# A change to a kernel

A Trainium2 kernel in raw Bass. Each change is traced through the code before it is run; then its result is given, and at the end why.

## The inputs

From the reference program:

~~~python
D_MODEL = 1024
BATCH = 1
SEQ = 512
DEPTH = 1
HEAD_DIM = 64
A_Q_HEADS = 6
A_KV_HEADS = 2
A_GROUPS = A_Q_HEADS // A_KV_HEADS
B_Q_HEADS = 6
B_KV_HEADS = 2
B_GROUPS = B_Q_HEADS // B_KV_HEADS
M_HEADS = 4
N_MEM = 256
GRID_W = 64
Q_BLOCK = 128
WINDOW = 128
ROPE_THETA = 10000.0
N_BRANCHES = 3
N_EXPERTS = 32
TOP_K = 4
D_EXPERT = D_MODEL
SWIGLU_ALPHA = 1.702
SWIGLU_LIMIT = 7.0
MOE_BLOCK = 128
EPS = 1e-6
A_Q = A_Q_HEADS * HEAD_DIM
A_KV = A_KV_HEADS * HEAD_DIM
B_Q = B_Q_HEADS * HEAD_DIM
B_KV = B_KV_HEADS * HEAD_DIM
M_Q = M_HEADS * HEAD_DIM
GATE_W = N_BRANCHES * D_MODEL
IN_WIDTH = A_Q + 2 * A_KV + B_Q + 2 * B_KV + M_Q + GATE_W
kernel_name = "hybrid_gated_gqa_window_memory_moe_encoder"
_drawn_inputs = setup_inputs
def setup_inputs(seed: int = 0) -> dict:
    key = jax.random.key(seed)
    ks = jax.random.split(key, 24)
    f32 = jnp.float32
    w = lambda k, shape, fan_in: jax.random.normal(k, shape, f32) * fan_in ** -0.5
    gain = lambda k, shape: 1.0 + 0.02 * jax.random.normal(k, shape, f32)
    small = lambda k, shape, sc: sc * jax.random.normal(k, shape, f32)
    L = DEPTH
    return {
        "x": jax.random.normal(ks[0], (BATCH, SEQ, D_MODEL), f32),
        "mem": jax.random.normal(ks[1], (BATCH, N_MEM, D_MODEL), f32),
        "norm_mix": gain(ks[2], (L, D_MODEL)),
        "w_in": w(ks[3], (L, D_MODEL, IN_WIDTH), D_MODEL),
        "q_norm_a": gain(ks[4], (L, HEAD_DIM)),
        "k_norm_a": gain(ks[5], (L, HEAD_DIM)),
        "sink_b": small(ks[6], (L, B_Q_HEADS), 0.5),
        "norm_mem": gain(ks[7], (L, D_MODEL)),
        "w_mem_kv": w(ks[8], (L, D_MODEL, 2 * M_Q), D_MODEL),
        "w_branch_a": w(ks[9], (L, A_Q, D_MODEL), A_Q),
        "w_branch_b": w(ks[10], (L, B_Q, D_MODEL), B_Q),
        "w_branch_m": w(ks[11], (L, M_Q, D_MODEL), M_Q),
        "w_out": w(ks[12], (L, D_MODEL, D_MODEL), D_MODEL),
        "norm_ffn": gain(ks[13], (L, D_MODEL)),
        "w_router": w(ks[14], (L, D_MODEL, N_EXPERTS), D_MODEL),
        "b_router": small(ks[15], (L, N_EXPERTS), 0.01),
        "w_gate_up": w(ks[16], (L, N_EXPERTS, D_MODEL, 2 * D_EXPERT), D_MODEL),
        "b_gate_up": small(ks[17], (L, N_EXPERTS, 2 * D_EXPERT), 0.02),
        "w_down": w(ks[18], (L, N_EXPERTS, D_EXPERT, D_MODEL), D_EXPERT),
        "b_down": small(ks[19], (L, N_EXPERTS, D_MODEL), 0.02),
        "norm_final": gain(ks[20], (D_MODEL,)),
    }
def setup_inputs(seed=0):
    import zlib
    import numpy as np
    out = dict(_drawn_inputs(seed))
    spreads = {}
    factors = {'norm_mix': 3.018,
     'q_norm_a': 6.422,
     'k_norm_a': 7.023,
     'sink_b': 61.576,
     'norm_mem': 5.471,
     'b_gate_up': 18.361,
     'b_down': 21.312,
     'norm_final': 8.678,
     'norm_ffn': 4.428,
     'b_router': 6.634}
    for name, (base, spread) in spreads.items():
        noise = np.random.default_rng([zlib.crc32(name.encode()), seed]).standard_normal(out[name].shape)
        drawn = base * np.exp(spread * noise) if base else spread * noise
        out[name] = __import__('jax').numpy.asarray(drawn.astype(out[name].dtype))
    for name, factor in factors.items():
        out[name] = (out[name] * factor).astype(out[name].dtype)
    return out
~~~

## The kernel

This version passes the check below. Parts that the changes do not touch are left out, as marked.

~~~python
from contextlib import ExitStack
import numpy as np
import concourse.bass as bass
from concourse import mybir
ALU = mybir.AluOpType
ACT = mybir.ActivationFunctionType
AX_X = mybir.AxisListType.X
F32 = mybir.dt.float32
F32R = mybir.dt.float32r
BF16 = mybir.dt.bfloat16
I32 = mybir.dt.int32
U32 = mybir.dt.uint32
P = 128
D = 1024
SEQ = 512
TB = SEQ // P
KD = D // P
N_MEM = 256
MB = N_MEM // P
HD = 64
N_Q = 6
GROUPS = 3
M_HEADS = 4
GRID_W = 64
EPS = 1e-6
SCALE = HD ** -0.5
MASKED = -1e30
N_EXP = 32
TOP_K = 4
ALPHA = 1.702
LIMIT = 7.0
SLOTS = 96
MAX_JOBS = (SEQ * TOP_K + N_EXP * (SLOTS - 1)) // SLOTS + 1
MOST_BLOCKS = -(-SEQ // SLOTS)
MIN_PAIRS = SEQ * TOP_K // SLOTS // 2
NJ = MAX_JOBS + MAX_JOBS % 2 + 1
CHOICES = TB * TOP_K
LIMIT_SIG = LIMIT * ALPHA
QA, KA, VA = 0, 384, 512
QB, KB, VB = 640, 1024, 1152
QM, GATES = 1280, 1536
COLS = 512
UNIT = KD * COLS
W_ROPE = 4 * TB * HD
def constants():
    pos = np.arange(SEQ, dtype=np.int32)
    def cos_sin(p, d):
        inv = np.float32(10000.0) ** (-np.arange(0, d, 2, dtype=np.float32) / np.float32(d))
        ang = p.astype(np.float32)[:, None] * inv[None, :].astype(np.float32)
        c, s = np.cos(ang), np.sin(ang)
        return np.concatenate([c, c], 1), np.concatenate([-s, s], 1)
# ... lines 52 to 58 left out
    for t in range(TB):
        cols[:, t] = t * P + p
    cols[:, 4] = SEQ + p + 1
    cols[:, 6] = p
    cols[:, 7] = 1.0
    before = (p[:, None] < p[None, :]).astype(np.float32)
    counter = np.broadcast_to(p[None, :].astype(np.float32), (P, P))
    mask_prev = np.where(p[None, :] >= p[:, None], 0.0, MASKED)
    mask_next = np.where(p[None, :] <= p[:, None], 0.0, MASKED)
    fixed = np.concatenate([np.eye(P), counter, cols, before, mask_prev, mask_next], 1)
    return np.ascontiguousarray(fixed.astype(np.float32)), np.ascontiguousarray(rope.astype(np.float32))
class Tally:
    def __init__(self, eng, sem, start=0):
        self.eng, self.sem, self.n = eng, sem, start
    def inc(self, ins):
        ins.then_inc(self.sem, 1)
        self.n += 1
    def link(self, ins):
        self.inc(ins)
        self.eng.wait_ge(self.sem, self.n)
def encoder_kernel(nc, x, mem, norm_mix, w_in, q_norm_a, k_norm_a, sink_b, norm_mem, w_mem_kv,
# ... lines 80 to 82 left out
    with ctx:
        KIB = 1024
        base = -(-nc.sbuf_base // 32) * 32
        ctx.enter_context(nc.sbuf_tensor("whole_sbuf", [P, (nc.sbuf_usable_end - base - 64) // 4], F32))
        def sb(name, shape, dt, at):
            return nc.alloc_sbuf_tensor_at(name, shape, dt, offset=base + at)
        def sem(name):
            return ctx.enter_context(nc.semaphore(name))
# ... lines 91 to 99 left out
        probs = sb("probs", [P, TB, COLS], F32, 120 * KIB)
        y_hi = sb("y_hi", [P, KD, SEQ], F32R, 96 * KIB)
        y_lo = sb("y_lo", [P, KD, SEQ], F32R, 112 * KIB)
        h_hi = sb("h_hi", [P, KD, SEQ], F32R, 128 * KIB)
        h_lo = sb("h_lo", [P, KD, SEQ], F32R, 144 * KIB)
        mem_hi = sb("mem_hi", [P, KD, N_MEM], F32R, 160 * KIB)
        mem_lo = sb("mem_lo", [P, KD, N_MEM], F32R, 168 * KIB)
        y_t = sb("y_t", [P, KD, SEQ], F32, 160 * KIB)
        kv_mem = sb("kv_mem", [P, MB, COLS], F32, 166 * KIB)
        merged = sb("merged", [P, TB, D], F32, 160 * KIB)
        h2 = sb("h2", [P, TB, D], F32, 160 * KIB)
        bias_f = sb("bias_f", [96, 3 * D], F32, 176 * KIB)
        q_t = sb("q_t", [P, N_Q, SEQ], F32, 176 * KIB)
        k_t = sb("k_t", [P, SEQ], F32, 188 * KIB)
        probs_t = sb("probs_t", [P, TB, SEQ], F32, 190 * KIB)
        rope_sb = sb("rope_sb", [P, 2, TB, HD], F32, 190 * KIB)
        rope_cos = sb("rope_cos", [P, 512], F32, 194 * KIB)
# ... lines 117 to 126 left out
        def small(name, shape, dt):
            nonlocal at
            t = sb(name, shape, dt, at)
            size = int(np.prod(shape[1:])) * (2 if dt == BF16 else 4)
            at += -(-size // 32) * 32
            return t
# ... lines 133 to 160 left out
        before = small("before", [P, P], F32)
# ... lines 162 to 192 left out
        A_AT = (96, 104, 64, 72, 80, 88, 32, 40, 48, 56, 144, 152)
# ... lines 194 to 197 left out
        xt_lo = sb("xt_lo", [P, KD, SLOTS], F32R, 163 * KIB)
        xg = [sb(f"xg{i}", [SLOTS, D], F32, (166 + 4 * i) * KIB) for i in range(2)]
        at_hi = sb("at_hi", [P, KD, SLOTS], F32R, 174 * KIB)
        at_lo = sb("at_lo", [P, KD, SLOTS], F32R, 177 * KIB)
        sg_sb = sb("sg_sb", [SLOTS, D], F32, 180 * KIB)
        act_sb = sb("act_sb", [SLOTS, D], F32, 184 * KIB)
        y_sb = sb("y_sb", [SLOTS, D], F32, 188 * KIB)
        at = 192 * KIB
        job_table = small("job_table", [1, 2, 64], I32)
# ... lines 207 to 213 left out
        no_rows = small("no_rows", [SLOTS, 1], I32)
        gather_row = small("gather_row", [SLOTS, 2], I32)
        sum_row = small("sum_row", [SLOTS, 2], I32)
        job_hot_b = small("job_hot_b", [96, NJ], BF16)
# ... lines 218 to 224 left out
        ps = ctx.enter_context(nc.psum_tensor("ps", [P, 8, 512], F32))
        h2_rows = nc.dram_tensor("h2_rows", (SEQ + SLOTS, D), F32).ap()
        x_rows = nc.dram_tensor("x_rows", (SEQ + SLOTS, D), F32).ap()
# ... lines 228 to 261 left out
        qk_low = sem("qk_low")
        qk_high = sem("qk_high")
        score_ps = sem("score_ps")
        max_ready = sem("max_ready")
        exp_done = sem("exp_done")
        sink_done = sem("sink_done")
        probs_ready = sem("probs_ready")
        pt_ps = sem("pt_ps")
        pt_done = sem("pt_done")
        y_ps = sem("y_ps")
        y_done = sem("y_done")
        y_hi_done = sem("y_hi_done")
        y_lo_done = sem("y_lo_done")
        gate_done = sem("gate_done")
        gated_done = sem("gated_done")
        merge_done = sem("merge_done")
        mt_ps = sem("mt_ps")
        m_hi_done = sem("m_hi_done")
        m_lo_done = sem("m_lo_done")
        x2_done = sem("x2_done")
        sq2_done = sem("sq2_done")
        ms2_ready = sem("ms2_ready")
        rt2_ready = sem("rt2_ready")
        h2_done = sem("h2_done")
        h2t_ps = sem("h2t_ps")
        h2t_a = sem("h2t_a")
        h2t_d = sem("h2t_d")
        lt_ps = sem("lt_ps")
        lt_sb = sem("lt_sb")
        lg_ps = sem("lg_ps")
        rows_out = sem("rows_out")
        top_ready = sem("top_ready")
        top_exp = sem("top_exp")
        chosen_ready = sem("chosen_ready")
        place_ps = sem("place_ps")
        blocks_ready = sem("blocks_ready")
        blocks_ps = sem("blocks_ps")
        hot_ready = sem("hot_ready")
        hot_ps = sem("hot_ps")
        vals_ready = sem("vals_ready")
        slots_ps = sem("slots_ps")
        hot_b_ready = sem("hot_b_ready")
        limits_ready = sem("limits_ready")
        table_ready = sem("table_ready")
        slots_ready = sem("slots_ready")
        xg_in = [sem(f"xg_in{i}") for i in range(2)]
        x_ps = sem("x_ps")
        xt_hi_done = sem("xt_hi_done")
        xt_lo_done = sem("xt_lo_done")
        expert_gu_ready = sem("expert_gu_ready")
        expert_dn_ready = sem("expert_dn_ready")
        under_limit = sem("under_limit")
        sg_ready = sem("sg_ready")
        l_ready = sem("l_ready")
        gs_ready = sem("gs_ready")
        act_ready = sem("act_ready")
        at_ps = sem("at_ps")
        at_hi_done = sem("at_hi_done")
        at_lo_done = sem("at_lo_done")
        y_ready = sem("y_ready")
        gate_kept = sem("gate_kept")
        added = sem("added")
        marked = sem("marked")
        rows_kept = sem("rows_kept")
        xf_in = [sem(f"xf_in{t}") for t in range(TB)]
        fgain_in = sem("fgain_in")
        fsq_done = sem("fsq_done")
        fms_ready = sem("fms_ready")
        frt_ready = sem("frt_ready")
        out_ready = sem("out_ready")
        out_done = sem("out_done")
        w_in_k = w_in[0].rearrange("(k p) n -> p k n", p=P)
        w_kv_k = w_mem_kv[0].rearrange("(k p) n -> p k n", p=P)
        w_out_k = w_out[0].rearrange("(k p) n -> p k n", p=P)
        def kview(t, k, n):
            return t[:, 0:k * n].rearrange("p (k n) -> p k n", k=k)
        def unit_parts(u):
            r = kview(raw[u % 2], KD, COLS)
            if u < 3:
                return [(r, w_in_k[:, :, u * COLS:(u + 1) * COLS])]
            if u == 3:
                return [(r, w_kv_k)]
            if u >= 16:
                return [(r, w_out_k[:, :, (u - 16) * COLS:(u - 15) * COLS])]
            half, branch = (u - 4) // 2 // 3, (u - 4) // 2 % 3
            if u % 2 == 0:
                c = GATES + branch * D + half * COLS
                return [(r, w_in_k[:, :, c:c + COLS])]
            n = slice(half * COLS, (half + 1) * COLS)
            if branch == 2:
                return [(r[:, 0:2, :], w_branch_m[0].rearrange("(k p) n -> p k n", p=P)[:, :, n])]
            w = (w_branch_a, w_branch_b)[branch][0].rearrange("(g j d) n -> g d j n", g=2, d=HD)
            return [(r[HD * g:HD * (g + 1), 0:GROUPS, :], w[g][:, :, n]) for g in range(2)]
        UNITS = 18
        BANK = [0 if u == 3 else 4 * (u % 2) for u in range(18)]
        UNIT_K = [KD] * 4 + [KD, 3, KD, 3, KD, 2] * 2 + [KD, KD]
        UNIT_TB = [TB, TB, TB, MB] + [TB] * 14
        GEMMS = [0]
# ... lines 360 to 365 left out
        def halves(u):
            mid = (UNIT_K[u] + 1) // 2
            return ((0, mid), (mid, UNIT_K[u]))
        def split_high(act, u):
            if u >= 2:
                act.wait_ge(gemm_ps, GEMMS[u - 1])
            for a, b in halves(u):
                act.wait_ge(*((first_in, 16) if u == a == 0 else (raw_in[u % 2], RAW_BASE[u])))
                nc.scalar.activation(wh[u % 2][:, a * COLS:b * COLS], raw[u % 2][:, a * COLS:b * COLS],
                                     ACT.Copy).then_inc(wh_done, 1)
        def split_low(dve, u, parts=(0, 1)):
            for n in parts:
                a, b = halves(u)[n]
                dve.wait_ge(wh_done, 2 * u + n + 1)
                nc.vector.tensor_tensor(wl[u % 2][:, a * COLS:b * COLS], raw[u % 2][:, a * COLS:b * COLS],
                                        wh[u % 2][:, a * COLS:b * COLS].bitcast(F32), ALU.subtract).then_inc(wl_done, 1)
        HEADS = [("a", GROUPS * g + j, g, j) for g in range(2) for j in range(GROUPS)]
        HEADS += [("m", m // 2 + GROUPS * (m % 2), m % 2, 6 + m // 2) for m in range(M_HEADS)]
        HEADS += [("b", GROUPS * g + j, g, GROUPS + j) for g in range(2) for j in range(GROUPS)]
        NH = len(HEADS)
        FIRST = {n: "amb".index(HEADS[n][0]) for n in range(NH) if n == 0 or HEADS[n][0] != HEADS[n - 1][0]}
        FIRST_B = M_HEADS + N_Q
        WIDTH = {"m": N_MEM, "a": SEQ, "b": 3 * P}
        PAIRS = (GROUPS, M_HEADS // 2, GROUPS)
        PREP_BANKS = [0, 4, 7, 11]
        PREP_LOW = [0, 4, 7, 11]
        PREP_HIGH = [0, 3, 5, 8]
        def window(qb):
            lo, hi = max(qb - 1, 0), min(qb + 2, TB)
            return lo, hi, lo - (qb - 1)
        wgu = w_gate_up[0].rearrange("e (k p) n -> e p k n", p=P)
        wdn = w_down[0].rearrange("e (k p) n -> e p k n", p=P)
        DN_PARTS = KD // 2
        PARTS, A_SLOTS, H_SLOTS = KD + DN_PARTS, 12, 8
        H_LEAD, LOW_LEAD = 8, 7
        W1, G1 = 2 * UNITS, GEMMS[UNITS]
        def value(i, per_pair, plus):
            return i * (2 * per_pair) + plus
        def stream(b, p):
            return KD + b * PARTS + p
        def wait_raw(eng, i, m):
            eng.wait_ge(part_in[m % A_SLOTS], i * 32 + 16 * (m // A_SLOTS + 1))
        def wait_high(eng, i, m):
            eng.wait_ge(wh_done, i * (2 * PARTS) + (W1 + m + 1))
        def wait_low(eng, i, m):
            eng.wait_ge(wl_done, i * (2 * PARTS) + (W1 + m + 1))
        def wait_part(eng, i, m):
            eng.wait_ge(gemm_ps, i * (2 * PARTS) + (G1 + m + 1))
        block = ctx.enter_context(nc.Block())
        @block.sync
        def _(sp):
# ... lines 417 to 419 left out
            def load_unit(u):
                if u >= 2:
                    sp.wait_ge(wl_done, 2 * (u - 1))
                for dst, src in unit_parts(u):
                    sp.dma_start(dst, src).then_inc(raw_in[u % 2], 16)
# ... lines 425 to 450 left out
            def load_gu(e, m, k):
                sp.dma_start(a_w[m % A_SLOTS][:], wgu[e, :, k, :]).then_inc(part_in[m % A_SLOTS], 16)
            def load_dn(e, m, q):
                sp.dma_start(a_w[m % A_SLOTS][:].rearrange("p (k n) -> p k n", k=2), wdn[e, :, 2 * q:2 * q + 2, :]).then_inc(part_in[m % A_SLOTS], 16)
            for k in (0, 1):
                load_gu(0, k, k)
            for n in range(2):
                sp.wait_ge(wl_done, 2 * (UNITS - 1 + n))
                for k in (2 + 2 * n, 3 + 2 * n):
                    load_gu(0, k, k)
            sp.dma_start(h2_rows[SEQ:SEQ + SLOTS, :], x[0, 0:SLOTS, :]).then_inc(rows_out, 16)
            sp.wait_ge(gemm_ps, GEMMS[UNITS - 1])
            for k in (6, 7):
# ... lines 464 to 473 left out
            with sp.Fori(0, pairs_but_one) as i:
                for b in range(2):
                    e_gu = sp.value_load(job_table[0:1, 0, bass.ds(i * 2 + b + 1, 1)], min_val=0, max_val=N_EXP - 1)
                    e_dn = sp.value_load(job_table[0:1, 0, bass.ds(i * 2 + b, 1)], min_val=0, max_val=N_EXP - 1)
                    for k in range(KD):
                        wait_part(sp, i, stream(b, k) - A_SLOTS)
                        load_gu(e_gu, stream(b, k), k)
                    for q in range(DN_PARTS):
                        wait_part(sp, i, stream(b, KD + q) - A_SLOTS)
                        load_dn(e_dn, stream(b, KD + q), q)
            e_last = [sp.value_load(job_table[0:1, 0, bass.ds(pairs_but_one * 2 + b, 1)], min_val=0, max_val=N_EXP - 1) for b in range(2)]
            for p in range(PARTS + DN_PARTS):
                m = stream(0, p)
# ... lines 487 to 492 left out
            sp.dma_start(final_gain[:], norm_final.rearrange("(a n) -> a n", a=1).to_broadcast([P, D])).then_inc(fgain_in, 16)
            sp.wait_ge(added, pairs_but_one * 32 + 48)
            for t in range(TB):
                sp.dma_start(xf[:, t, :], x_rows[t * P:(t + 1) * P, :]).then_inc(xf_in[t], 16)
# ... lines 497 to 501 left out
        def _(act):
# ... lines 503 to 521 left out
            def take_mem():
                for q in range(KD // 2):
                    act.wait_ge(tr_ps, KD + q + 1)
                    for k in (2 * q, 2 * q + 1):
                        ins = nc.scalar.activation(mem_hi[:, k, :], ps[:, 4 + q, (k % 2) * N_MEM:(k % 2 + 1) * N_MEM], ACT.Identity,
                                                   scale=gains[:, KD + k:KD + k + 1])
                    ins.then_inc(h_hi_done, 1)
            def take_proj(u, pieces, row=0):
                for t in range(UNIT_TB[u]):
                    if u == 0 and t == 2:
                        take_mem()
                    act.wait_ge(gemm_ps, GEMMS[u] + t + 1)
                    for dst, a, b in pieces(t):
                        src, n = ps[:, BANK[u] + t, a:b], b - a
                        if n == N_Q * HD:
                            dst = dst.rearrange("p (j g d) -> p g j d", g=2, d=HD)
                            src = src.rearrange("p (g j d) -> p g j d", g=2, d=HD)
                        ins = nc.scalar.activation(dst, src, ACT.Copy, scale=row_rstd[:, row + t:row + t + 1])
                    ins.then_inc(proj_done, 1)
# ... lines 541 to 548 left out
            def prepare(b):
                for j in range(PAIRS[b]):
                    act.wait_ge(qk_ps, PREP_BANKS[b] + j + 1)
                    nc.scalar.activation(q_t[0:HD, j, :], ps[0:HD, 4 + j, :], ACT.Copy).then_inc(qk_low, 1)
                act.wait_ge(qk_ps, PREP_BANKS[b + 1])
                nc.scalar.activation(k_t[:], ps[:, 4 + PAIRS[b], :], ACT.Copy).then_inc(qk_low, 1)
# ... lines 555 to 568 left out
            def take_probs_t(n):
                kind = HEADS[n][0]
                if n:
                    act.wait_ge(y_ps, n)
                for qb in range(TB):
                    act.wait_ge(pt_ps, TB * n + qb + 1)
                    lo, hi = window(qb)[:2] if kind == "b" else (0, WIDTH[kind] // P)
                    nc.scalar.activation(probs_t[:, lo:hi, qb * P:(qb + 1) * P],
                                         ps[:, 4 + qb % 2, 0:(hi - lo) * P].rearrange("p (c q) -> p c q", q=P),
                                         ACT.Copy).then_inc(pt_done, 1)
            def take_y(n):
                half, chunk = HEADS[n][2:]
                act.wait_ge(y_ps, n + 1)
                nc.scalar.activation(y_t[HD * half:HD * (half + 1), chunk, :], ps[HD * half:HD * (half + 1), 6 + n % 2, :],
                                     ACT.Copy).then_inc(y_done, 1)
# ... lines 584 to 604 left out
            def take_merged(ks):
                for k in ks:
                    act.wait_ge(mt_ps, k + 1)
                    nc.scalar.activation(h_hi[:, k, :], ps[:, k, :], ACT.Copy).then_inc(m_hi_done, 1)
# ... lines 609 to 620 left out
            def square(t):
                act.wait_ge(x2_done, TB + t + 1)
                if t:
                    act.wait_ge(sq2_done, t)
                nc.scalar.activation(ps[:, 2:4, :], x2[:, t, :].rearrange("p (a n) -> p a n", a=2), ACT.Square,
                                     accum_out=row_ss[:, t:t + 1]).then_inc(sq2_done, 1)
                act.wait_ge(ms2_ready, t + 1)
                nc.scalar.activation(row_rt[:, t:t + 1], row_ms[:, t:t + 1], ACT.Sqrt).then_inc(rt2_ready, 1)
            def take_h2(t):
                act.wait_ge(h2t_ps, t + 1)
                if t:
                    act.wait_ge(lt_ps, t)
                nc.scalar.activation(h2_t[:, 0:4, :], ps[:, 0, :].rearrange("p (k m) -> p k m", k=4),
                                     ACT.Copy).then_inc(h2t_a, 1)
            def moe_high(i, m):
                wait_raw(act, i, m)
                if m >= H_SLOTS or not isinstance(i, int):
                    wait_part(act, i, m - H_SLOTS)
                nc.scalar.activation(h_w[m % H_SLOTS][:], a_w[m % A_SLOTS][:], ACT.Copy).then_inc(wh_done, 1)
# ... lines 640 to 655 left out
            def of_two_banks(n):
                return ps[:, n:n + 2, 0:4 * SLOTS]
            def name_gu(j):
                nc.scalar.activation(expert_gu[:], job_hot_b[:, bass.ds(j, 1)].to_broadcast([96, SLOTS]), ACT.Copy).then_inc(expert_gu_ready, 1)
            def name_dn(j):
                nc.scalar.activation(expert_dn[:], job_hot_b[:, bass.ds(j, 1)].to_broadcast([96, SLOTS]), ACT.Copy).then_inc(expert_dn_ready, 1)
            def take_xt(j):
                act.wait_ge(x_ps, j + 1)
                nc.scalar.activation(xt_hi[:].rearrange("p (h k) m -> p h (k m)", h=2), of_two_banks(6), ACT.Copy).then_inc(xt_hi_done, 1)
            def take_act(j):
                act.wait_ge(at_ps, j + 1)
                nc.scalar.activation(at_hi[:].rearrange("p (h k) m -> p h (k m)", h=2), of_two_banks(6), ACT.Copy).then_inc(at_hi_done, 1)
            def sigmoid(j):
                nc.scalar.activation(sg_sb[:].rearrange("p (h n) -> p h n", h=2), ps[0:SLOTS, 0:2, :], ACT.Relu, bias=limits[0:SLOTS, 0:1],
                                     scale=-1.0).then_inc(under_limit, 1)
                act.wait_ge(under_limit, j + 1)
                nc.scalar.activation(sg_sb[:], sg_sb[:], ACT.Sigmoid, bias=limits[0:SLOTS, 1:2], scale=-ALPHA).then_inc(sg_ready, 1)
            def keep_gate(j, b):
                nc.scalar.activation(y_gate[:, b:b + 1], slot_gates[:, bass.ds(j, 1)], ACT.Copy).then_inc(gate_kept, 1)
            def take_y(j, b):
                act.wait_ge(gate_kept, j + 1)
                act.wait_ge(added, j * 16 + 16)
                nc.scalar.activation(y_sb[:].rearrange("p (h n) -> p h n", h=2), ps[0:SLOTS, 4:6, :], ACT.Copy,
                                     scale=y_gate[:, b:b + 1]).then_inc(y_ready, 1)
            for m in (4, 5):
# ... lines 681 to 728 left out
            name_dn(pairs_but_one * 2 + 1)
            take_act(pairs_but_one * 2 + 1)
            take_y(pairs_but_one * 2, 0)
            keep_gate(pairs_but_one * 2 + 1, 1)
            wait_part(act, pairs_but_one, stream(0, PARTS + DN_PARTS - 1))
            take_y(pairs_but_one * 2 + 1, 1)
            for t in range(TB):
                act.wait_ge(xf_in[t], 16)
                nc.scalar.activation(ps[:, 2 * t:2 * t + 2, :], xf[:, t, :].rearrange("p (a n) -> p a n", a=2), ACT.Square,
                                     accum_out=f_ss[:, t:t + 1]).then_inc(fsq_done, 1)
                act.wait_ge(fms_ready, t + 1)
                nc.scalar.activation(f_rt[:, t:t + 1], f_ms[:, t:t + 1], ACT.Sqrt).then_inc(frt_ready, 1)
        @block.gpsimd
        def _(pool):
            step = Tally(pool, pool_chain)
            pool.dma_start(band[:, 0:2, :], fixed[:, 3 * P + 8:5 * P + 8].rearrange("p (a n) -> p a n", a=2)).then_inc(band_in, 16)
            pool.dma_start(ident_b[:], fixed[:, 0:P]).then_inc(band_in, 16)
            nc.gpsimd.memset(ones[:], 1.0)
            nc.gpsimd.memset(band[:, 2, :], MASKED).then_inc(ones_ready, 1)
            for g in range(3):
                rows = slice(N_EXP * g, N_EXP * (g + 1))
                pool.dma_start(bias_f[rows, 0:2 * D], b_gate_up[0]).then_inc(bias_in, 16)
                pool.dma_start(bias_f[rows, 2 * D:3 * D], b_down[0]).then_inc(bias_in, 16)
            pool.wait_ge(bias_in, 96)
            def to_parts(rows):
                step.inc(nc.gpsimd.tensor_copy(bias_gu[rows, :], bias_f[rows, 0:2 * D]))
                step.link(nc.gpsimd.tensor_copy(bias_down[rows, :], bias_f[rows, 2 * D:3 * D]))
            def take_off(rows):
                step.inc(nc.gpsimd.tensor_tensor(bias_f[rows, 0:2 * D], bias_f[rows, 0:2 * D], bias_gu[rows, :], ALU.subtract))
                step.link(nc.gpsimd.tensor_tensor(bias_f[rows, 2 * D:3 * D], bias_f[rows, 2 * D:3 * D], bias_down[rows, :],
                                                  ALU.subtract))
            to_parts(slice(0, 96))
            for lo in (32, 64):
                take_off(slice(lo, lo + 32))
                to_parts(slice(lo, lo + 32))
            take_off(slice(64, 96))
            to_parts(slice(64, 96))
            nc.gpsimd.memset(q_t[:], 0.0).then_inc(q_zero, 1)
            def mark(n):
                pool.wait_ge(marked, n)
                nc.gpsimd.tensor_tensor(mark_sb[:], ones[0:1, 0:1], ones[0:1, 0:1], ALU.mult).then_inc(marked, 1)
            def keep_row(row, j):
                nc.gpsimd.tensor_tensor(row, slot_rows[:, bass.ds(j, 1)], no_rows[:], ALU.add).then_inc(rows_kept, 1)
            def gather(s):
                nc.gpsimd.indirect_dma_start(out=xg[s][:], out_offset=None, in_=h2_rows,
                                             in_offset=bass.IndirectOffsetOnAxis(ap=gather_row[:, s:s + 1], axis=0)).then_inc(xg_in[s], 16)
            def add_rows(s):
                nc.gpsimd.indirect_dma_start(out=x_rows, out_offset=bass.IndirectOffsetOnAxis(ap=sum_row[:, s:s + 1], axis=0),
                                             in_=y_sb[:], in_offset=None, compute_op=ALU.add).then_inc(added, 16)
            pool.dma_start(x_rows[SEQ:SEQ + SLOTS, :], x[0, 0:SLOTS, :]).then_inc(added, 16)
            pool.wait_ge(rows_out, 16 * (1 + 2 * TB))
            nc.gpsimd.memset(limits[:, 0:1], LIMIT)
            nc.gpsimd.memset(limits[:, 1:2], LIMIT_SIG).then_inc(limits_ready, 1)
            nc.gpsimd.memset(no_rows[:], 0).then_inc(marked, 1)
            nc.gpsimd.memset(mark_sb[:], 0.0).then_inc(marked, 1)
            pool.wait_ge(marked, 2)
            pool.wait_ge(slots_ready, 1)
            for j in range(2):
                keep_row(gather_row[:, j:j + 1], j)
                pool.wait_ge(rows_kept, j + 1)
                gather(j)
            pool.wait_ge(x_ps, 1)
            keep_row(gather_row[:, 0:1], 2)
            pool.wait_ge(rows_kept, 3)
            gather(0)
            pairs_but_one = pool.value_load(job_table[0:1, 1, 1:2], min_val=MIN_PAIRS - 1, max_val=NJ // 2 - 1)
            def scatter(j, b):
                pool.wait_ge(y_ready, j + 2)
                pool.wait_ge(added, j * 16 + 16)
                mark(j * 3 + 4)
                add_rows(b)
            with pool.Fori(0, pairs_but_one) as i:
                for b in range(2):
                    j = i * 2 + b
                    pool.wait_ge(x_ps, j + 2)
                    mark(j * 3 + 2)
                    keep_row(gather_row[:, 1 - b:2 - b], j + 3)
                    keep_row(sum_row[:, b:b + 1], j)
                    pool.wait_ge(rows_kept, j * 2 + 5)
                    mark(j * 3 + 3)
                    gather(1 - b)
                    scatter(j, b)
            for b in range(2):
                j = pairs_but_one * 2 + b
                mark(j * 3 + 2)
                keep_row(sum_row[:, b:b + 1], j)
                pool.wait_ge(rows_kept, pairs_but_one * 4 + 4 + b)
                mark(j * 3 + 3)
                scatter(j, b)
            pool.wait_ge(added, pairs_but_one * 32 + 48)
            pool.wait_ge(xg_in[0], pairs_but_one * 16 + 32)
        @block.vector
        def _(dve):
            step = Tally(dve, dve_chain)
            dve.wait_ge(tr_ps_gain, 1)
            nc.vector.tensor_copy(gains[:], ps[:, 0, 0:2 * KD]).then_inc(gains_ready, 1)
            dve.wait_ge(gains_ready, 1)
            for k in range(KD):
                dve.wait_ge(h_hi_done, k + 1)
                nc.vector.scalar_tensor_tensor(out=h_lo[:, k, :], in0=ps[:, k, :], scalar=gains[:, k:k + 1],
                                               in1=h_hi[:, k, :].bitcast(F32), op0=ALU.mult, op1=ALU.subtract).then_inc(h_lo_done, 1)
            split_low(dve, 0)
            split_low(dve, 1)
            dve.wait_ge(sq_done, TB + MB)
            nc.vector.tensor_scalar(row_ms[:, 0:6], row_ss[:, 0:6], 1.0 / D, EPS, ALU.mult, ALU.add).then_inc(ms_ready, 1)
            dve.wait_ge(rt_ready, 1)
            nc.vector.reciprocal(row_rstd[:, 0:6], row_rt[:, 0:6]).then_inc(rstd_ready, 1)
# ... lines 836 to 845 left out
            step.link(nc.vector.tensor_tensor(squares[:], proj[:, :, 0:COLS], proj[:, :, 0:COLS], ALU.mult))
            step.link(nc.vector.tensor_reduce(head_ss[:], squares[:].rearrange("p t (h d) -> p (t h) d", d=HD), AX_X, ALU.add))
            nc.vector.tensor_scalar(head_ss[:], head_ss[:], 1.0 / HD, EPS, ALU.mult, ALU.add).then_inc(ms_ready, 1)
            dve.wait_ge(rt_ready, 2)
            step.link(nc.vector.reciprocal(head_ss[:], head_rt[:]))
# ... lines 851 to 858 left out
            def rotate(t, c0, table, by_cos, by_sin, groups):
# ... lines 860 to 868 left out
                dve.wait_ge(dve_chain, step.n)
                total = nc.vector.tensor_tensor(v, by_cos[:], by_sin[:], ALU.add)
                if table is rope_b and t == TB - 1:
                    total.then_inc(rope_done, 1)
                else:
                    step.link(total)
            for t in range(TB):
                rotate(t, QA, rope_sb, rope_cos, rope_sin, 2)
            nc.vector.tensor_scalar(sinks8[:], sinks[:].rearrange("p (h a) -> p h a", a=1).to_broadcast([P, N_Q, TB]), 1.0 / SCALE, None,
                                    ALU.mult).then_inc(rope_done, 1)
            split_low(dve, 3)
            split_low(dve, 4)
            def prepare(b):
                for j in range(PAIRS[b]):
                    dve.wait_ge(qk_ps, PREP_BANKS[b] + j + 1)
                    nc.vector.tensor_copy(q_t[HD:P, GROUPS + j, :], ps[HD:P, 4 + j, :]).then_inc(qk_high, 1)
            def maxima(n, half):
                kind, h = HEADS[n][:2]
                qs = slice(2 * half, 2 * half + 2)
                dve.wait_ge(score_ps, TB * n + 2 * half + 2)
                m = head_max[:, n % 2, qs]
                step.link(nc.vector.tensor_reduce(m, ps[:, qs, 0:WIDTH[kind]], AX_X, ALU.max))
                if kind == "b":
                    step.link(nc.vector.tensor_tensor(m, m, sinks8[:, h, qs], ALU.max))
                nc.vector.tensor_scalar(neg_max[:, n % 2, qs], m, -SCALE, None, ALU.mult).then_inc(max_ready, 1)
            def normalise(n, half):
                kind = HEADS[n][0]
                qs = slice(2 * half, 2 * half + 2)
                total = row_sum[:, n % 2, qs]
                dve.wait_ge(exp_done, TB * n + 2 * half + 2)
                if kind == "b":
                    dve.wait_ge(sink_done, 2 * (n - FIRST_B) + half + 1)
                    step.link(nc.vector.tensor_tensor(total, total, sink_exp[:, n % 2, qs], ALU.add))
                step.link(nc.vector.reciprocal(row_inv[:, n % 2, qs], total))
                for qb in range(2 * half, 2 * half + 2):
                    p = probs[:, qb, 0:WIDTH[kind]]
                    nc.vector.tensor_scalar(p, p, row_inv[:, n % 2, qb:qb + 1], None, ALU.mult).then_inc(probs_ready, 1)
            dve.wait_ge(q_zero, 1)
            for n in range(NH):
# ... lines 908 to 925 left out
            def take_merged(ks):
                for k in ks:
                    dve.wait_ge(m_hi_done, k + 1)
                    nc.vector.tensor_tensor(h_lo[:, k, :], ps[:, k, :], h_hi[:, k, :].bitcast(F32), ALU.subtract).then_inc(m_lo_done, 1)
            for i in range(6):
# ... lines 931 to 936 left out
                for t in range(TB):
# ... lines 938 to 947 left out
                    dve.wait_ge(gated_done, TB * i + t + 1)
                    nc.vector.tensor_tensor(m, m, gated[:, t % 2, :], ALU.add).then_inc(merge_done, 1)
                if i == 5:
                    split_low(dve, 16, (1,))
                    take_merged(range(KD // 2, KD))
                split_low(dve, 7 + 2 * i)
            def moe_low(i, m):
                wait_high(dve, i, m)
                nc.vector.tensor_tensor(l_w[m % A_SLOTS][:], a_w[m % A_SLOTS][:], h_w[m % H_SLOTS][:].bitcast(F32),
                                        ALU.subtract).then_inc(wl_done, 1)
            def add_x(n, t):
                dve.wait_ge(gemm_ps, GEMMS[16 + n] + t + 1)
                v = x2[:, t, n * COLS:(n + 1) * COLS]
                nc.vector.tensor_tensor(v, v, ps[:, 4 * n + t, :], ALU.add).then_inc(x2_done, 1)
            def norm_h2(t):
                dve.wait_ge(sq2_done, t + 1)
                nc.vector.tensor_scalar(row_ms[:, t:t + 1], row_ss[:, t:t + 1], 1.0 / D, EPS, ALU.mult, ALU.add).then_inc(ms2_ready, 1)
                dve.wait_ge(rt2_ready, t + 1)
                step.link(nc.vector.reciprocal(row_rstd[:, t:t + 1], row_rt[:, t:t + 1]))
                nc.vector.scalar_tensor_tensor(out=h2[:, t, :], in0=x2[:, t, :], scalar=row_rstd[:, t:t + 1], in1=ffn_gain[:],
                                               op0=ALU.mult, op1=ALU.mult).then_inc(h2_done, 1)
            def take_h2(t):
                dve.wait_ge(h2t_ps, t + 1)
                if t:
                    dve.wait_ge(lt_ps, t)
                nc.vector.tensor_copy(h2_t[:, 4:8, :], ps[:, 1, :].rearrange("p (k m) -> p k m", k=4)).then_inc(h2t_d, 1)
            def add_router_bias(t):
                dve.wait_ge(lt_ps, t + 1)
                nc.vector.tensor_scalar(logits_t[:, t, :], ps[0:N_EXP, 4 + t, 0:P], router_b[:, 0:1], None, ALU.add).then_inc(lt_sb, 1)
            def take_top(t):
                dve.wait_ge(lg_ps, t + 1)
                step.link(nc.vector.tensor_copy(logits[:, t, :], ps[:, 4 + t, P:P + N_EXP]))
                step.link(nc.vector.max(top_v[:, t, :], logits[:, t, :]))
                step.inc(nc.vector.max_index(top_i[:, t, :], top_v[:, t, :], logits[:, t, :]))
                nc.vector.tensor_scalar(top_neg[:, t:t + 1], top_v[:, t, 0:1], -1.0, None, ALU.mult).then_inc(top_ready, 1)
            experts = counter[:, 0:N_EXP].rearrange("p (e k) -> p e k", k=1).to_broadcast([P, N_EXP, TOP_K])
            def choose(t):
                dve.wait_ge(dve_chain, step.n)
                step.link(nc.vector.tensor_copy(top_if[:, t, :], top_i[:, t, :]))
                step.link(nc.vector.tensor_tensor(one_hot[:, t, :, :], experts,
                                                  top_if[:, t:t + 1, 0:TOP_K].to_broadcast([P, N_EXP, TOP_K]), ALU.is_equal))
                step.link(nc.vector.tensor_reduce(chosen[:, t, :], one_hot[:, t, :, :], AX_X, ALU.add))
                ins = nc.vector.tensor_tensor(chosen_sum[:, t + 1, :], chosen_sum[:, t, :], chosen[:, t, :], ALU.add)
                if t == TB - 1:
                    ins.then_inc(chosen_ready, 1)
                else:
                    step.inc(ins)
# ... lines 995 to 1017 left out
            step.inc(nc.vector.tensor_scalar(dest_vals[:, :, 0].rearrange("p (t k) -> p t k", t=TB),
                                             cols[:, 0:TB].rearrange("p (t a) -> p t a", a=1).to_broadcast([P, TB, TOP_K]), 1.0, None, ALU.add))
            dve.wait_ge(top_exp, TB)
            step.link(nc.vector.reciprocal(top_inv[:], top_sum[:]))
# ... lines 1022 to 1024 left out
            for m in range(MOST_BLOCKS):
                step.inc(nc.vector.tensor_scalar(count_gt[:, m, :], ps[:, 0, P:P + N_EXP], float(SLOTS * m), None, ALU.is_gt))
            dve.wait_ge(dve_chain, step.n)
            step.link(nc.vector.tensor_reduce(blocks[:], count_gt[:].rearrange("p m e -> p e m"), AX_X, ALU.add))
            step.link(nc.vector.tensor_scalar(blocks[:, 0:1], blocks[:, 0:1], 1.0, None, ALU.max))
            for g in range(3):
                step.inc(nc.vector.tensor_tensor_scan(blocks_end[:, g, :], ones[:, 0:N_EXP], blocks[:], 0.0, ALU.mult, ALU.add))
            dve.wait_ge(dve_chain, step.n)
            for g in range(3):
                nc.vector.tensor_tensor(blocks_start[:, g, :], blocks_end[:, g, :], blocks[:], ALU.subtract).then_inc(blocks_ready, 1)
            step.inc(nc.vector.tensor_scalar(job_table[0:1, 1, 1:2], blocks_end[0:1, 0, N_EXP - 1:N_EXP], 0.5, -0.75, ALU.mult, ALU.add))
            dve.wait_ge(blocks_ready, 3)
            step.link(nc.vector.scalar_tensor_tensor(out=place[:], in0=blocks_start[:, 0:1, :].to_broadcast([P, TB, N_EXP]), scalar=float(SLOTS),
                                                     in1=ps[:, 0, 0:P].rearrange("p (t e) -> p t e", t=TB), op0=ALU.mult, op1=ALU.add))
            for t in range(TB):
                step.inc(nc.vector.tensor_tensor(place_hot[:, t, :, :], one_hot[:, t, :, :],
                                                 place[:, t, :].rearrange("p (e k) -> p e k", k=1).to_broadcast([P, N_EXP, TOP_K]), ALU.mult))
            dve.wait_ge(dve_chain, step.n)
            for t in range(TB):
                step.inc(nc.vector.tensor_reduce(dest[:, t * TOP_K:(t + 1) * TOP_K], place_hot[:, t, :, :].rearrange("p e k -> p k e"), AX_X, ALU.add))
            dve.wait_ge(dve_chain, step.n)
            step.link(nc.vector.tensor_scalar(dest_job[:], dest[:], 1.0 / SLOTS, 0.5 / SLOTS - 0.5, ALU.mult, ALU.add))
# ... lines 1047 to 1049 left out
            def spread(v, n):
                return v.rearrange("p (c a) -> p c a", a=1).to_broadcast([P, TOP_K, n])
            def numbers(n):
                return counter[:, 0:n].rearrange("p (a j) -> p a j", a=1).to_broadcast([P, TOP_K, n])
# ... lines 1054 to 1069 left out
            nc.vector.scalar_tensor_tensor(out=slot_rows[:], in0=row_miss[:], scalar=-1.0, in1=ps[0:SLOTS, 3, 0:NJ],
                                           op0=ALU.add, op1=ALU.add).then_inc(slots_ready, 1)
            dve.wait_ge(hot_ps, 1)
            step.link(nc.vector.tensor_copy(job_table[0:1, 0, 0:NJ], ps[0:1, 2, 0:NJ]))
            nc.vector.memset(table_end[:], 0.0).then_inc(table_ready, 1)
            def low_xt(j):
                dve.wait_ge(xt_hi_done, j + 1)
                nc.vector.tensor_tensor(xt_lo[:].rearrange("p (h k) m -> p h (k m)", h=2), ps[:, 6:8, 0:4 * SLOTS],
                                        xt_hi[:].bitcast(F32).rearrange("p (h k) m -> p h (k m)", h=2), ALU.subtract).then_inc(xt_lo_done, 1)
            def low_act(j):
                dve.wait_ge(at_hi_done, j + 1)
                nc.vector.tensor_tensor(at_lo[:].rearrange("p (h k) m -> p h (k m)", h=2), ps[:, 6:8, 0:4 * SLOTS],
                                        at_hi[:].bitcast(F32).rearrange("p (h k) m -> p h (k m)", h=2), ALU.subtract).then_inc(at_lo_done, 1)
            def clamp(j):
                nc.vector.tensor_scalar(act_sb[:].rearrange("p (h n) -> p h n", h=2), ps[0:SLOTS, 2:4, :], LIMIT, -LIMIT,
                                        ALU.min, ALU.max).then_inc(l_ready, 1)
            def activate(j):
                dve.wait_ge(sg_ready, j + 1)
                sg = sg_sb[:].rearrange("p (h n) -> p h n", h=2)
                nc.vector.scalar_tensor_tensor(out=sg, in0=ps[0:SLOTS, 0:2, :], scalar=LIMIT, in1=sg,
                                               op0=ALU.min, op1=ALU.mult).then_inc(gs_ready, 1)
                dve.wait_ge(l_ready, j + 1)
                dve.wait_ge(gs_ready, j + 1)
                nc.vector.scalar_tensor_tensor(out=act_sb[:], in0=act_sb[:], scalar=1.0, in1=sg_sb[:],
                                               op0=ALU.add, op1=ALU.mult).then_inc(act_ready, 1)
            for m in (1, 2):
                moe_low(0, m)
# ... lines 1097 to 1133 left out
            for t in range(TB):
                dve.wait_ge(fsq_done, t + 1)
                nc.vector.tensor_scalar(f_ms[:, t:t + 1], f_ss[:, t:t + 1], 1.0 / D, EPS, ALU.mult, ALU.add).then_inc(fms_ready, 1)
                dve.wait_ge(frt_ready, t + 1)
                step.link(nc.vector.reciprocal(f_rstd[:, t:t + 1], f_rt[:, t:t + 1]))
# ... lines 1139 to 1141 left out
        def _(pe):
            def three(bank, hi, lo, w_hi, w_lo, start, stop):
                nc.tensor.matmul(bank, hi, w_hi, start=start, stop=False)
                nc.tensor.matmul(bank, hi, w_lo, start=False, stop=False)
                return nc.tensor.matmul(bank, lo, w_hi, start=False, stop=stop)
            def gemm(u, hi, lo, free, ks=None, ready=None):
                n_k = UNIT_K[u]
                ks = ks or range(n_k)
# ... lines 1150 to 1162 left out
            def turn(bank, col, src):
                n = src.shape[0]
                return nc.tensor.transpose(ps[0:src.shape[1], bank, col:col + n], src, ident[0:n, 0:n])
# ... lines 1166 to 1227 left out
            def turn_probs(n, qb):
                kind = HEADS[n][0]
                pe.wait_ge(probs_ready, TB * n + qb + 1)
                if qb >= 2 or n:
                    pe.wait_ge(pt_done, TB * n + qb - 1)
                lo, hi, off = window(qb) if kind == "b" else (0, WIDTH[kind] // P, 0)
                for c in range(hi - lo):
                    last = turn(4 + qb % 2, c * P, probs[:, qb, (off + c) * P:(off + c + 1) * P])
                last.then_inc(pt_ps, 1)
# ... lines 1237 to 1266 left out
            def turn_merged(ks, free):
                if ks[0]:
                    pe.wait_ge(merge_done, 4 * TB)
                for k in ks:
                    free(k)
                    for t in range(TB):
                        last = turn(k, t * P, merged[:, t, k * P:(k + 1) * P])
                    last.then_inc(mt_ps, 1)
            for i in range(6):
                def gate_bank(t):
                    if i == 0:
                        pe.wait_ge(exp_done, TB * NH)
                    else:
                        pe.wait_ge(gate_done, TB * (i - 1) + t + 1)
                def branch_bank(t):
                    if i == 0:
                        pe.wait_ge(y_lo_done, 1)
                    else:
                        pe.wait_ge(gated_done, TB * (i - 1) + t + 1)
# ... lines 1286 to 1293 left out
            turn_merged(range(mid, KD), lambda k: None)
            gemm(16, h_hi, h_lo, lambda t: None, range(mid, KD), lambda k: pe.wait_ge(m_lo_done, k + 1))
            def turn_h2(t):
                pe.wait_ge(h2_done, t + 1)
                if t:
                    pe.wait_ge(h2t_a, t)
                    pe.wait_ge(h2t_d, t)
                for k in range(KD):
                    last = turn(k // 4, (k % 4) * P, h2[:, t, k * P:(k + 1) * P])
                last.then_inc(h2t_ps, 1)
            def route(t):
                pe.wait_ge(router_in, 64)
                pe.wait_ge(h2t_a, t + 1)
                pe.wait_ge(h2t_d, t + 1)
                for k in range(KD):
                    last = nc.tensor.matmul(ps[0:N_EXP, 4 + t, 0:P], router_w[:, k, :], h2_t[:, k, :], start=k == 0, stop=k == KD - 1)
                last.then_inc(lt_ps, 1)
            def turn_logits(t):
                pe.wait_ge(lt_sb, t + 1)
                turn(4 + t, P, logits_t[:, t, :]).then_inc(lg_ps, 1)
            def router_between(t):
                if t == 2:
                    turn_h2(0)
                if t == 3:
                    route(0)
                    turn_h2(1)
# ... lines 1320 to 1341 left out
            def turn_tokens(s):
                for k in range(KD):
                    last = turn(6 + k // 4, (k % 4) * SLOTS, xg[s][:, k * P:(k + 1) * P])
                last.then_inc(x_ps, 1)
            def turn_act(j):
                pe.wait_ge(act_ready, j + 1)
                for k in range(KD):
                    last = turn(6 + k // 4, (k % 4) * SLOTS, act_sb[:, k * P:(k + 1) * P])
                last.then_inc(at_ps, 1)
# ... lines 1351 to 1390 left out
            pe.wait_ge(table_ready, 1)
            pe.wait_ge(xg_in[0], 16)
            turn_tokens(0)
            gate_up(0, 0, 0, lambda k: None)
            pe.wait_ge(xg_in[1], 16)
            turn_tokens(1)
            pairs_but_one = pe.value_load(job_table[0:1, 1, 1:2], min_val=MIN_PAIRS - 1, max_val=NJ // 2 - 1)
            with pe.Fori(0, pairs_but_one) as i:
                for b in range(2):
                    j = i * 2 + b
                    def last_act(k):
                        if k == 1:
                            turn_act(j)
                    def next_tokens(q):
                        if q == 0:
                            pe.wait_ge(xg_in[b], i * 16 + 32)
                            turn_tokens(b)
                    pe.wait_ge(gs_ready, j + 1)
# ... lines 1409 to 1412 left out
            def last_act_but_one(k):
                if k == 1:
                    turn_act(j)
            def last_act_of_all(q):
                if q == 2:
                    turn_act(j + 1)
# ... lines 1419 to 1423 left out
_INS = ["x", "mem", "norm_mix", "w_in", "q_norm_a", "k_norm_a", "sink_b", "norm_mem", "w_mem_kv", "w_branch_a", "w_branch_b",
        "w_branch_m", "w_out", "norm_ffn", "w_router", "b_router", "w_gate_up", "b_gate_up", "w_down", "b_down", "norm_final"]
def kernel(**inputs):
# ... lines 1427 to 1431 left out
    for name, a in [(n, inputs[n]) for n in _INS] + [("fixed", fixed), ("rope", rope)]:
        a = np.ascontiguousarray(a)
        arrays[f"in_{name}"] = a
        args.append(nc.dram_tensor(f"in_{name}", a.shape, mybir.dt.from_np(a.dtype), kind="ExternalInput").ap())
    out = nc.dram_tensor("out_x", (1, SEQ, D), F32, kind="ExternalOutput").ap()
# ... lines 1437 to 1440 left out
~~~

## The check

Each version is built for the chip and then run in the instruction-level simulator with its race detector on. The run must end, and the outputs must be finite and agree with the reference within bounds. A version can fail by a data race, a semaphore race, a deadlock, NaN or inf, wrong values, a read of memory that it has not written, or a refusal by the build. The simulator fills memory that was never written with NaN and refuses most reads of bytes that still belong to an earlier tile.

## Change 1, to the kernel above

~~~diff
--- before.py
+++ after.py
@@ -304,6 +304,7 @@
         limits_ready = sem("limits_ready")
         table_ready = sem("table_ready")
         slots_ready = sem("slots_ready")
+        xg_clear = sem("xg_clear")
         xg_in = [sem(f"xg_in{i}") for i in range(2)]
         x_ps = sem("x_ps")
         xt_hi_done = sem("xt_hi_done")
@@ -771,16 +772,22 @@
                 nc.gpsimd.tensor_tensor(row, slot_rows[:, bass.ds(j, 1)], no_rows[:], ALU.add).then_inc(rows_kept, 1)
             def gather(s):
                 nc.gpsimd.indirect_dma_start(out=xg[s][:], out_offset=None, in_=h2_rows,
-                                             in_offset=bass.IndirectOffsetOnAxis(ap=gather_row[:, s:s + 1], axis=0)).then_inc(xg_in[s], 16)
+                                             in_offset=bass.IndirectOffsetOnAxis(ap=gather_row[:, s:s + 1], axis=0),
+                                             bounds_check=SEQ - 1, oob_is_err=False).then_inc(xg_in[s], 16)
             def add_rows(s):
                 nc.gpsimd.indirect_dma_start(out=x_rows, out_offset=bass.IndirectOffsetOnAxis(ap=sum_row[:, s:s + 1], axis=0),
-                                             in_=y_sb[:], in_offset=None, compute_op=ALU.add).then_inc(added, 16)
+                                             in_=y_sb[:], in_offset=None, bounds_check=SEQ - 1, oob_is_err=False,
+                                             compute_op=ALU.add).then_inc(added, 16)
             pool.dma_start(x_rows[SEQ:SEQ + SLOTS, :], x[0, 0:SLOTS, :]).then_inc(added, 16)
             pool.wait_ge(rows_out, 16 * (1 + 2 * TB))
             nc.gpsimd.memset(limits[:, 0:1], LIMIT)
             nc.gpsimd.memset(limits[:, 1:2], LIMIT_SIG).then_inc(limits_ready, 1)
             nc.gpsimd.memset(no_rows[:], 0).then_inc(marked, 1)
             nc.gpsimd.memset(mark_sb[:], 0.0).then_inc(marked, 1)
+            pool.wait_ge(h2t_ps, TB)
+            for s in range(2):
+                nc.gpsimd.memset(xg[s][:], 0.0).then_inc(xg_clear, 1)
+            pool.wait_ge(xg_clear, 2)
             pool.wait_ge(marked, 2)
             pool.wait_ge(slots_ready, 1)
             for j in range(2):
~~~

### Trace

1. Hunks in order.
 - Hunk 1: one new semaphore, `xg_clear`.
 - Hunk 2a: `gather` gains `bounds_check=SEQ - 1, oob_is_err=False` (limit 511); it touches `xg[s]`, `h2_rows`, `xg_in[s]`.
 - Hunk 2b: `add_rows` gains the same limit; it touches `y_sb`, `x_rows`, `added`.
 - Hunk 2c: Pool waits `h2t_ps` for 4, zeroes `xg[0]` and `xg[1]`, and waits `xg_clear` for 2.

2. `xg_clear`: two increments of 1 come from the two memsets, and there is one wait, for 2, on Pool. No other line increments or clears it. The sum is exact and only the full sum satisfies the wait.

3. Which bytes do the memsets cover? `xg{i}` is `[SLOTS, D]` F32 at `(166 + 4 * i) * KIB`, so 166–170 and 170–174 KiB on partitions 0–95. `h2` is `[P, TB, D]` at 160 KiB, covering 160–176: t=1 at 164–168, t=2 at 168–172, t=3 at 172–176. The memsets thus overwrite parts of three `h2` blocks, and every reader of `h2` must be finished first.

4. Readers of `h2`: PE in `turn_h2(t)`, whose last transpose carries `last.then_inc(h2t_ps, 1)`, once per t. `pool.wait_ge(h2t_ps, TB)` needs 4, reached only after t=3. The Trainium skill's tensor-engine page says matmuls complete in program order, and a transpose is a matmul there, so the last increment covers the seven transposes ahead of it. The other reader is the store into `h2_rows`. Its issuing lines are left out, but `pool.wait_ge(rows_out, 16 * (1 + 2 * TB))` asks for 144: one padding DMA and eight row DMAs. That wait stands above the memsets, so the stores have landed.

5. Writers and older aliases: `h2` is written by DVE with `h2_done`, on which `turn_h2` waits, so the write precedes the memset through PE. `merged`, `mem_lo`, `kv_mem` and `y_t` share the range but belong to stages before `h2` is written. `xt_lo` at 163 (3 KiB) ends at 166; `at_hi` starts at 174. Neither meets `xg`. Some small buffers have left-out addresses; those used while `h2` is live cannot lie here.

6. Could the new wait stall? Before its fourth `h2t_ps`, `turn_h2(3)` needs `h2_done` 4, `h2t_a` 3 and `h2t_d` 3, from DVE and ACT. Those depend on `sq2_done`, `ms2_ready`, `lt_ps`. Pool's later products, `marked`, `rows_kept`, `xg_in`, serve the expert stage. `limits_ready` is incremented before the new wait. No cycle appears.

7. Memset against gather, both from Pool: could the descriptors run ahead of the Q7 cores' writes? `pool.wait_ge(xg_clear, 2)` stands before the first `gather(0)`, and the skill's GPSIMD page says completion means that the data has landed. PE reads `xg` after `xg_in[0]` 16 and so after both.

8. Which indices are skipped? `cols[:, 4] = SEQ + p + 1`, and `slot_rows` adds -1, so an empty slot p appears to name row 512+p, at most 607; a filled slot names 0–511. The limit 511 separates them exactly if it is an inclusive largest row index. The padding to `SEQ + SLOTS` rows agrees with that reading. The Trainium skill does not describe the bounds argument.

9. What does an empty slot hold? First job: zeros. Third job, `gather(0)` again: the row left by job 0 in that slot, or zero. Middle and last jobs likewise: always zero or a real `h2` row, finite. Is NaN possible? Without the memsets never-written or stale bytes might appear; with them all 96 partitions are covered. The transposes keep slots separate, and the matmuls keep them as columns of the stationary operand and output rows, so a stale slot does not enter a filled one.

10. `add_rows` with a skipped index: `x_rows` rows 512+ are read by nothing printed; the final load takes rows 0–511. Filled slots still add `y_sb`. Counts: `added` starts with 16 from the padding load and gains 16 per scatter, as `j * 16 + 16` expects, provided a skipped element still counts in completion. The skill says that all 16 engines post for SWDGE whatever the shape.

11. Reuse: `gather(1 - b)` still follows `x_ps >= j + 2`, so PE has finished with that buffer. `no_rows` and `mark_sb` still have `pool.wait_ge(marked, 2)` before use.

12. Forecast: no fault was found. The riskiest access is the memset over `h2`'s bytes, closed by `pool.wait_ge(h2t_ps, TB)` together with the `rows_out` wait. The remaining doubt is the bounds argument's behaviour. A pass is expected.

Verdict before the run: it passes the check (chance of passing: 86 in 100).

### Result

The version passed the check. It also gave the right result on a Trainium2 chip.

## Why change 1 passed

A near version failed with a data race:

~~~text
RaceCondition: Single-core race (core 0)
WRITE(xg0_182) without proper synchronization with prior op READ(h2_75) which is PE instruction #1943, but this WRITE is only synchronized with PE instructions through #1933.
Prior Instruction I-5589 :  PE Matmult wait:S[h2t_d]>=2 out=[dt.float32@ps_set:[[4096, 128], [1, 128]]] in=[dt.float32@ident_109_set:[[128, 128], [1, 128]], dt.float32@h2_75_set+2048:[[4096, 128], [1, 128]]] start_tensor_calc=True stop_tensor_calc=True is_transpose=True tile_size=(128, 128) tile_position=(0, 0) 
Current Instruction I-1853 :  PL Memset out=[dt.float32@xg0_182_set:[[1024, 96], [1, 1024]]] mode=Const constant=0  update:S[xg_clear]++1
~~~

From that version to this one:

~~~diff
--- before.py
+++ after.py
@@ -785,4 +785,5 @@
             nc.gpsimd.memset(no_rows[:], 0).then_inc(marked, 1)
             nc.gpsimd.memset(mark_sb[:], 0.0).then_inc(marked, 1)
+            pool.wait_ge(h2t_ps, TB)
             for s in range(2):
                 nc.gpsimd.memset(xg[s][:], 0.0).then_inc(xg_clear, 1)
~~~

The delicate place is the early zeroing of `xg`. `xg0` lies at 166–170 KiB and `xg1` at 170–174, over `h2`, whose t=2 block is at 168–172. PE reads that block in `turn_h2(2)`.

`pool.wait_ge(rows_out, 16 * (1 + 2 * TB))` shows that the DMA stores landed; it does not cover PE's transposes of t=2 and t=3, since the message gives order with PE only through #1933. `pool.wait_ge(h2t_ps, TB)` does: the semaphore reaches 4 when the last transpose of t=3 completes, and by the tensor-engine page matmuls complete in program order.

The near version lacks just that line. The message names the pair: PE #1943, a transpose with `wait:S[h2t_d]>=2` reading `h2` at element 2048 (t=2, k=0, byte 168 KiB), against memset I-1853 of `xg0`, ordered with PE only through #1933. The deciding rule, from the message, is that a write by one engine needs a synchronised order after another engine's earlier read of the same bytes.

Before the change the first writer of `xg` was the gather, behind `pool.wait_ge(slots_ready, 1)`, which follows the routing of all tokens and hence `turn_h2(3)`. The new memsets stand above that wait, so they need their own. Skipped rows leave zeros or an old real row, finite either way.

The trace in hindsight. Step 4 decided it: it found PE as a reader of `h2` and closed it with `h2t_ps` reaching 4, the very line the near version lacks. Step 4's store into `h2_rows` and step 5's small buffers rested on left-out lines, as did part of step 6. Steps 8 and 10 relied on a guess about `bounds_check` and about completion counts for skipped rows; the simulator pass and the right result on the chip settle both for this kernel and these inputs.

To carry over. When a clear of an aliased buffer is added ahead of the wait that guarded its first writer, check that a wait covers every engine still reading the old tile; a wait on the DMA stores of that tile need not cover all the PE transposes that read it too.
